# A change to a kernel

A Trainium2 kernel in raw Bass. Each change is traced through the code before it is run; then its result is given, and at the end why.

## The inputs

From the reference program:

~~~python
D_MODEL = 1024
BATCH = 1
SEQ = 512
DEPTH = 1
CHUNK = 64
Q_BLOCK = 128
N_MEM = 256
HEAD_DIM = 64
A_HEADS = 4
A_QK_DIM = HEAD_DIM
A_V_DIM = 2 * HEAD_DIM
B_HEADS = 8
B_DIM = HEAD_DIM
B_LEFT_CHUNKS = 8
B_BAND = B_LEFT_CHUNKS + 1
REL_CLIP = 128
C_HEADS = 4
C_DIM = 128
D_FF = 2816
ROPE_THETA = 10000.0
EPS = 1e-6
NEG = -1e30
N_BRANCH = 3
A_Q = A_HEADS * 2 * A_QK_DIM
A_V = A_HEADS * A_V_DIM
B_W = B_HEADS * B_DIM
C_W = C_HEADS * C_DIM
BRANCH_W = 512
IN_COLS = 2 * A_Q + A_V + 3 * B_W + C_W
_first_inputs = first_inputs
_narrow_inputs = first_inputs
MEM_LEN = 256
NSA_HEADS = 16
NSA_KV_GROUPS = 4
NSA_HPG = NSA_HEADS // NSA_KV_GROUPS
CMP_LEN = 32
CMP_STRIDE = 16
CMP_HIDDEN = 256
SEL_BLOCK = 64
SEL_TOPK = 8
WINDOW = 512
ROPE_THETA_2 = 500000.0
ROPE_DIM = HEAD_DIM // 4
RNN_WIDTH = D_MODEL
RNN_BLOCKS = 16
RNN_BLOCK_DIM = RNN_WIDTH // RNN_BLOCKS
CONV_WIDTH = 4
RGLRU_C = 8.0
XATTN_HEADS = 4
XATTN_WIDTH = XATTN_HEADS * HEAD_DIM
D_FF_2 = 4 * D_MODEL
def setup_inputs(seed=0):
    out = dict(first_inputs(seed))
    for name, value in second_inputs(seed + 1).items():
        if name != "x":
            out[name + "_2"] = value
    return out
def setup_inputs(seed=0):
    import zlib
    import numpy as np
    out = dict(_drawn_inputs(seed))
    spreads = {}
    factors = {'mem_2': 8.0,
     'g_mix_2': 8.0,
     'w_in_2': 8.0,
     'cmp_pos_k_2': 8.0,
     'cmp_pos_v_2': 64.0,
     'w_cmp_k1_2': 8.0,
     'w_cmp_k2_2': 8.0,
     'w_cmp_v1_2': 8.0,
     'w_cmp_v2_2': 8.0,
     'conv_w_2': 64.0,
     'conv_b_2': 64.0,
     'w_rg_a_2': 64.0,
     'b_rg_a_2': 64.0,
     'w_rg_i_2': 64.0,
     'b_rg_i_2': 64.0,
     'rg_lambda_2': 64.0,
     'g_mem_2': 8.0,
     'w_mem_kv_2': 8.0,
     'w_xo_2': 8.0,
     'w_o_2': 8.0,
     'g_mlp_2': 64.0,
     'g_final_2': 8.062,
     'w_up_2': 6.456,
     'w_down_2': 5.896}
    for name, (base, spread) in spreads.items():
        noise = np.random.default_rng([zlib.crc32(name.encode()), seed]).standard_normal(out[name].shape)
        drawn = base * np.exp(spread * noise) if base else spread * noise
        out[name] = __import__('jax').numpy.asarray(drawn.astype(out[name].dtype))
    for name, factor in factors.items():
        out[name] = (out[name] * factor).astype(out[name].dtype)
    return out
~~~

## The kernel

This version passes the check below. Parts that the changes do not touch are left out, as marked.

~~~python
import math
from contextlib import ExitStack
import numpy as np
import concourse.bass as bass
from concourse import mybir
F32 = mybir.dt.float32
F32R = mybir.dt.float32r
ACT = mybir.ActivationFunctionType
ALU = mybir.AluOpType
AX = mybir.AxisListType
P = 128
T = 512
# ... lines 13 to 40 left out
for _name, _n in (
    ("ident", 128), ("mask_chunk", 512), ("mask_causal", 512), ("mask_cmp", 128), ("valid", 4),
    ("pads", 4), ("pad_cap", 4),
# ... lines 44 to 48 left out
def shape_constants():
# ... lines 50 to 66 left out
    put("pads", (T - 1 - tok.T).astype(f))
# ... lines 68 to 81 left out
def build(nc, a, out, stop=None):
    ctx = ExitStack()
    with ctx:
        sem = lambda name: ctx.enter_context(nc.semaphore(name))
        top = [16512]
        peak = [0]
        def place(name, shape, dt=F32, at=None):
# ... lines 89 to 113 left out
        st = place("st", [P, 96])
# ... lines 115 to 132 left out
        def C(name):
            at, n = CST_COLS[name]
            return cst[:, at:at + n]
# ... lines 136 to 138 left out
        ident = C("ident")
# ... lines 140 to 153 left out
        QZ = [place(f"QZ{s}", [P, T]) for s in range(4)]
# ... lines 155 to 159 left out
        QT = place("QT", [P, 4, T])
# ... lines 161 to 219 left out
        dve_step, act_step = sem("dve_step"), sem("act_step")
# ... lines 221 to 328 left out
        for n, its, steps, turns, maps, groups in (("A", 2, 16, 8, 2, 2), ("B", 4, 8, 8, 2, 1), ("C", 2, 8, 8, 2, 2),
# ... lines 330 to 335 left out
        s_full, s_taken, s_masked, s_exp, s_norm = (sem(x) for x in ("s_full", "s_taken", "s_masked", "s_exp", "s_norm"))
# ... lines 337 to 339 left out
        for n, per in (("A", 26), ("B", 8), ("C", 8), ("N0", 76), ("N1", 76), ("X", 8)):
# ... lines 341 to 360 left out
                            sp.wait_ge(w_lo[s], i + S["k0"])
                        load_tile(sp, S, i, s)
                loop(sp, S["its"], body)
            for tt in range(TT):
                sp.wait_ge(out_copied, DC)
                sp.dma_start(out[0, tt * P:(tt + 1) * P, :], xin[:, tt, :]).then_inc(sp_out, 16)
            sp.wait_ge(sp_out, 16 * TT)
        def pool_squares(pool, j, first=False):
            pool.wait_ge(sq_ready, 8 * j + 1)
            pool.memset(acc[:, :], 0.0).then_inc(acc_zero, 1)
            pool.wait_ge(acc_zero, j + 1)
            with pool.Fori(0, DC // 2) as i:
                for s in range(2):
                    pool.wait_ge(sq_ready, i * 2 + (8 * j + s + 1))
                    pool.wait_ge(sq_used, i * 2 + (8 * j + s + 2))
                    pool.tensor_tensor(acc[:, :], acc[:, :], sqb[s][:, :], ALU.add).then_inc(sq_used, 1)
        @block.gpsimd
        def _(pool):
            pool.memset(ones[:, :], 1.0).then_inc(pool_cst, 1)
            pool.memset(eps[:, :], EPS).then_inc(pool_cst, 1)
            pool.memset(kcT[:, :, :], 0.0).then_inc(pool_cst, 1)
            pool.memset(vcp[:, :, :], 0.0).then_inc(pool_cst, 1)
            pool.memset(diag[:, 0, 0:2], 0.0).then_inc(sq_used, 2)
            pool_squares(pool, 0)
            if stop == "mk": return
            pool_squares(pool, 1)
            for z in range(4):
                half = slice(64, 128) if z % 2 == 0 else slice(0, 64)
                pool.wait_ge(sq_used, 2 + 16) if z == 0 else pool.wait_ge(qz_zero, z)
                pool.memset(QZ[z][half, :], 0.0).then_inc(qz_zero, 1)
            if stop in ("aq", "ak", "av", "bq"): return
            for h in range(8):
                b = bias2[h % 2]
                if h < 2:
                    pool.wait_ge(o_free, O_RING + attn_at["B"]["O0"])
                else:
                    pool.wait_ge(s_masked, attn_at["B"]["S0"] + 4 * (h - 1))
                pool.dma_start(b[:, :], a["rel"][h]).then_inc(bias_in, 16)
                pool.wait_ge(bias_in, 16 * (h + 1))
                pool.tensor_tensor(b[:, T - P:T], b[:, T - P:T], C("mask_chunk")[:, T - P:T], ALU.add).then_inc(bias_ready, 1)
            if stop in ("gate0", "wo"): return
            pool_squares(pool, NORM["ffn2"])
            pool_squares(pool, NORM["final"])
            pool_squares(pool, NORM["g_mix"])
            if stop == "kc": return
            pool.wait_ge(h_lo, 8 * (HSET["g_mix"] + 1))
            pool.dma_start(spill, xT[:, :, :].rearrange("p c t -> p (c t)")).then_inc(spilled, 16)
            for m, n in enumerate("kv"):
                pool.dma_start(w1c[m][:, :, :], a[f"w_cmp_{n}1_2"][0].rearrange("(m p) n -> p m n", p=P)).then_inc(cmp_in, 16)
                pool.dma_start(w2c[:, m, :, :], a[f"w_cmp_{n}2_2"][0].rearrange("(c p) n -> p c n", p=P)).then_inc(cmp_in, 16)
            for m in range(2):
                for g in range(4):
                    pool.wait_ge(mm_free[2 * m + g // 2], 1 + stages["kc"]["m0"][2 * m + g // 2] + 1)
                    src = kcv[64 * (g % 2):64 * (g % 2) + 64, 2 * m + g // 2, :]
                    pool.dma_start(Z[m][0:64, g, :], src).then_inc(z_in[m], 16)
                    pool.dma_start(Z[m][64:128, g, 0:T - 1], src[:, 1:T]).then_inc(z_in[m], 16)
            pool.wait_ge(vc_done, 1)
            for m in range(2):
                pool.memset(wrg[m][:, :, :], 0.0).then_inc(wrg_zero, 1)
            pool.wait_ge(wrg_zero, 2)
            for m, n in enumerate("ai"):
                w = a[f"w_rg_{n}_2"][0].rearrange("(c b) i j -> b i c j", b=2)
                for b in range(2):
                    pool.dma_start(wrg[m][64 * b:64 * b + 64, :, 64 * b:64 * b + 64], w[b]).then_inc(rg_in, 16)
            if stop in ("xr", "gr", "m1", "q"): return
            pool.wait_ge(y1_done, DC)
            for z in range(4):
                half = slice(64, 128) if z < 2 else slice(0, 64)
                pool.wait_ge(qz_zero, 4 + z)
                pool.memset(QZ2[z][half, :], 0.0).then_inc(qz_zero, 1)
            pool.wait_ge(qz_zero, 8)
            pool.memset(PTc[:, :], 0.0).then_inc(qz_zero, 1)
            if stop in ("m0", "xo", "m2g"): return
            pool.wait_ge(pv_done, PV_RING + attn_at["X"]["M0"])
            pool.wait_ge(spilled, 16)
            pool.dma_start(xT[:, :, :].rearrange("p c t -> p (c t)"), spill).then_inc(spill_back, 16)
            if stop == "wo2": return
            pool_squares(pool, NORM["g_mlp"])
            pool_squares(pool, NORM["g_final"])
        class Order:
# ... lines 441 to 448 stand in the diff
                    for i in range(n):
                        at = self.n
                        body(i)
                        assert self.n == at + per, (self.n - at, per)
                else:
                    at = self.n
                    with self.eng.Fori(0, n) as i:
                        self.i, self.per = i, per
                        body(i)
                        assert self.n == at + per, (self.n - at, per)
                    self.i, self.n = None, at + n * per
        def full(S, b, i):
            return i + (S["m0"][b] + 1)
        def free_before(S, b, i):
            return i + (S["m0"][b] + 1)
        def free_after(S, b, i):
            return i + (S["m0"][b] + 2)
        def act_split(act, S, s, i):
            if S["name"] == LAST and isinstance(i, int) and i == S["its"] - 1:
                return
            act.wait_ge(w_raw[s], i * 16 + 16 * (S["k0"] + 2))
            if S["rel"][s] is None:
                act.wait_ge(slot0_used, i + (S["s0"] + 1))
            else:
                act.wait_ge(mm_full[S["rel"][s]], full(S, S["rel"][s], i))
            act.activation(whi[s][:, :], wraw[s][:, :], ACT.Copy).then_inc(w_hi[s], 1)
        def dve_split(dve, S, s, i):
            if S["name"] == LAST and isinstance(i, int) and i == S["its"] - 1:
                return
            dve.wait_ge(w_hi[s], i + (S["k0"] + 2))
            dve.tensor_tensor(wlo[s][:, :], wraw[s][:, :], f32(whi[s][:, :]), ALU.subtract).then_inc(w_lo[s], 1)
        def last_peeled(S, eng_loop):
            if S["name"] == LAST:
                def run(body):
                    eng_loop(S["its"] - 1, body)
                    body(S["its"] - 1)
                return run
            return lambda body: eng_loop(S["its"], body)
        def step_of(kind, t):
            if kind == "A":
                return t // 8, t % 2, (t % 8) // 2
            if kind == "N":
                h, r = t // 9, t % 9
                return (h, "c", 0) if r == 0 else (h, "s" if r < 5 else "w", (r - 1) % 4)
            return t // 4, 0, t % 4
        def width(kind, m, qt):
            if m == "c":
                return 4 * NC32
            return MEM if kind in ("C", "X") else P * (qt + 1)
        def turned(kind, t):
            return kind != "A" or t % 2 == 1
        def turn_no(kind, t):
            return t // 2 if kind == "A" else t
        def last_of_map(kind, t):
            if kind == "A":
                return t // 8 if t % 8 == 7 else None
            if kind == "N":
                h, r = t // 9, t % 9
                return {0: 3 * h, 4: 3 * h + 1, 8: 3 * h + 2}.get(r)
            return t // 4 if t % 4 == 3 else None
        def pt_of(kind, m, pt):
            if kind == "N":
                return (PTc, pt[0], pt[1])[m % 3]
            return pt[m % 2]
        def group_of(kind, m):
            return m if kind in ("A", "C") else m // 6 if kind == "N" else 0
        def S_(A, i, t):
            return i * A["n"] + (A["S0"] + t)
        def T_(A, i, u):
            return i * A["turns"] + (A["T0"] + u)
        def M_(A, i, m):
            return i * A["maps"] + (A["M0"] + m)
        def O_(A, i, g):
            return i * A["groups"] + (A["O0"] + g)
        def pe_attention(pe, name, q_of, k_of, v_of):
            kind = name[0]
            A = attn_at[name]
            pt = PT2 if kind in "NX" else PT
            stage0 = A["stage0"]
            def body(i):
                pe.wait_ge(staged, i + (stage0 + 1))
                for slot in range(A["n"] + 3):
                    if slot < A["n"]:
                        t = slot
                        h, m, qt = step_of(kind, t)
                        bank = ps[4 + t % 4]
                        pe.wait_ge(s_masked, S_(A, i, t) + (1 - S_RING)) if not (isinstance(i, int) and S_(A, i, t) < S_RING) else None
                        if m == "c":
                            for q in range(TT):
                                mm = pe.matmul(bank[:, q * NC32:(q + 1) * NC32], q_of(i, h, m, q), k_of(i, h, m, NC32), start=True, stop=True)
                        else:
                            n = width(kind, m, qt)
                            mm = pe.matmul(bank[:, 0:n], q_of(i, h, m, qt), k_of(i, h, m, n), start=True, stop=True)
                        mm.then_inc(s_full, 1)
                    t = slot - 3
                    if t >= 0 and turned(kind, t):
                        h, m, qt = step_of(kind, t)
                        u = turn_no(kind, t)
                        bank = ps[u % 2]
                        pe.wait_ge(s_norm, S_(A, i, t) + 1)
                        pe.wait_ge(t_free, T_(A, i, u) + 1)
                        if m == "c":
                            for q in range(TT):
                                mm = pe.transpose(bank[0:NC32, q * P:(q + 1) * P], Sm[t % 4][:, q * NC32:(q + 1) * NC32], ident)
                        else:
# ... lines 554 to 560 stand in the diff
                        g = group_of(kind, m)
                        u = turn_no(kind, te)
                        pe.wait_ge(t_free, T_(A, i, u) + (T_RING + 1))
                        if A["groups"] == 1:
                            if m == 0:
                                pe.wait_ge(o_free, O_(A, i, g) + O_RING)
                        elif kind != "N" or m % 6 == 0:
                            pe.wait_ge(o_free, O_(A, i, g) + 1)
                        obank = ps[2 + g % 2]
                        src = pt_of(kind, m, pt)
                        mm = v_of(i, m, src, obank)
                        mm.then_inc(pv_done, 1)
                    if kind == "A" and t >= 0 and t in (11, 15):
                        h = 0 if t == 11 else 1
                        pe.wait_ge(oa_ready, i * 2 + (h + 1))
                        for q in range(TT):
                            mm = pe.transpose(ps[2 + h][:, q * P:(q + 1) * P], of32[:, q * P:(q + 1) * P], ident)
                        mm.then_inc(oa_done, 1)
            loop(pe, A["its"], body)
        def act_attention(act, name, o_to):
            kind = name[0]
            A = attn_at[name]
            pt = PT2 if kind in "NX" else PT
            def head_output(i, h):
                act.wait_ge(pv_done, M_(A, i, h) + (PV_RING + 1))
                act.wait_ge(oa_done, i * 2 + h) if not (isinstance(i, int) and i * 2 + h == 0) else None
                act.activation(of_sq[:, :], ps[2 + h][:, :], ACT.Square).then_inc(oa_sq, 1)
                act.activation(of32[:, :], ps[2 + h][:, :], ACT.Copy).then_inc(oa_sq, 1)
                act.wait_ge(oa_red, i * 2 + (h + 1))
                act.activation(st[:, 24:28], st[:, 20:24], ACT.Sqrt, bias=eps[:, 0:1], scale=1.0 / P).then_inc(oa_sd, 1)
            def head_store(i, h):
                act.wait_ge(oa_done, i * 2 + (h + 1))
                act.activation(oT[:, i * 2 + h, :], ps[2 + h][:, :], ACT.Copy, scale=gs[:, 0:1]).then_inc(o_free, 1)
            def body(i):
                for slot in range(A["n"] + 2):
                    if slot < A["n"]:
                        t = slot
                        h, m, qt = step_of(kind, t)
                        n = width(kind, m, qt)
                        act.wait_ge(s_masked, S_(A, i, t) + 1)
                        if m == "c":
                            act.activation(Sm[t % 4][:, 0:n], Sm[t % 4][:, 0:n], ACT.Exp).then_inc(s_exp, 1)
                        else:
                            if m == "w":
                                at = (52 if qt == TT - 1 else 8) + t % 4
                                act.activation(st[:, 48 + t % 4:49 + t % 4], st[:, at:at + 1], ACT.Exp)
                            act.activation(Sm[t % 4][:, 0:n], Sm[t % 4][:, 0:n], ACT.Exp, bias=st[:, 8 + t % 4:9 + t % 4],
                                           scale=-1.0, accum_out=st[:, 12 + t % 4:13 + t % 4]).then_inc(s_exp, 1)
                    t = slot - 2
                    if t >= 0 and turned(kind, t):
                        h, m, qt = step_of(kind, t)
                        u = turn_no(kind, t)
                        bank = ps[u % 2]
                        te = next(x for x in range(t, A["n"]) if last_of_map(kind, x) is not None)
                        mp = last_of_map(kind, te)
                        dst = pt_of(kind, mp, pt)
                        act.wait_ge(t_full, T_(A, i, u) + 1)
                        act.wait_ge(pv_done, M_(A, i, mp) + (PV_RING - 2 if kind == "N" else PV_RING - 1))
                        if m == "c":
                            act.activation(dst[0:NC32, :], bank[0:NC32, :], ACT.Copy).then_inc(t_free, 1)
                        else:
                            nk = width(kind, m, qt) // P
                            act.activation(dst[:, 0:nk, qt * P:(qt + 1) * P], bank[:, 0:nk * P].rearrange("p (c q) -> p c q", c=nk),
                                           ACT.Copy).then_inc(t_free, 1)
                    if kind == "A":
                        if t in (9, 15):
                            head_output(i, 0 if t == 9 else 1)
# ... lines 628 to 634 stand in the diff
                            g = group_of(kind, mp)
                            if kind == "C" or (kind == "N" and mp % 6 == 5) or (kind in "BX" and mp == 1):
                                act.wait_ge(pv_done, M_(A, i, mp) + (PV_RING + 1))
                                act.activation(o_to(i, g), ps[2 + g % 2][:, :], ACT.Copy).then_inc(o_free, 1)
            loop(act, A["its"], body)
        def dve_attention(dve, order, name, stage_in, mask_of, gate_of=None):
            kind = name[0]
# ... lines 642 to 648 stand in the diff
                        n = width(kind, m, qt)
                        s_ = Sm[t % 4]
                        dve.wait_ge(s_full, S_(A, i, t) + 1)
                        if m == "c":
                            order(dve.tensor_tensor(s_[:, 0:n], ps[4 + t % 4][:, 0:n], C("mask_cmp"), ALU.add))
                            v = s_[:, 0:n].rearrange("p (q k) -> p q k", q=TT)
                            order(dve.tensor_reduce(st[:, 32:36], v, AX.X, ALU.max))
                            dve.tensor_tensor(v, v, st[:, 32:36].unsqueeze(2).broadcast_to([P, TT, NC32]), ALU.subtract).then_inc(s_masked, 1)
                        else:
# ... lines 658 to 663 stand in the diff
                            if m == "w" and qt == TT - 1:
                                order(scored)
# ... lines 666 to 689 stand in the diff
                                                         ALU.mult, ALU.add).then_inc(s_norm, 1)
                            elif kind == "N":
                                dve.tensor_scalar(s_[:, 0:n], s_[:, 0:n], st[:, 16 + c:17 + c], gate_of(i, h, m, qt),
                                                  ALU.mult, ALU.mult).then_inc(s_norm, 1)
                            else:
                                dve.tensor_scalar(s_[:, 0:n], s_[:, 0:n], st[:, 16 + c:17 + c], None, ALU.mult).then_inc(s_norm, 1)
                                if kind == "A":
                                    dve.wait_ge(s_norm, S_(A, i, t) + 1)
                    if kind == "A" and t in (10, 15):
                        h = 0 if t == 10 else 1
                        dve.wait_ge(oa_sq, i * 4 + (2 * h + 2))
                        dve.tensor_reduce(st[:, 20:24], of_sq[:, :].rearrange("p (q d) -> p q d", q=TT), AX.X, ALU.add).then_inc(oa_red, 1)
                        dve.wait_ge(oa_sd, i * 2 + (h + 1))
                        order(dve.reciprocal(st[:, 28:32], st[:, 24:28]))
                        v = of32[:, :].rearrange("p (q d) -> p q d", q=TT)
                        dve.tensor_tensor(v, v, st[:, 28:32].unsqueeze(2).broadcast_to([P, TT, P]), ALU.mult).then_inc(oa_ready, 1)
            order.loop(A["its"], A["order"], body)
        def attention_over(eng, name):
            A = attn_at[name]
            eng.wait_ge(t_free, T_RING + A["T0"] + A["its"] * A["turns"])
            eng.wait_ge(o_free, O_RING + A["O0"] + A["its"] * A["groups"])
        def mm3(pe, o, lh, ll, rh, rl, start, stop):
            pe.matmul(o, lh, rh, start=start, stop=False)
            pe.matmul(o, lh, rl, start=False, stop=False)
            return pe.matmul(o, ll, rh, start=False, stop=stop)
        def pe_cols(pe, S, banks, rh, rl, ready, n=T, width_=P):
            def body(i):
                for s in range(2):
                    nk, nc_ = S["shp"][s]
                    pe.wait_ge(w_lo[s], i + (S["k0"] + 1))
                    for g, b in enumerate(banks[s]):
                        pe.wait_ge(mm_free[b], free_before(S, b, i))
                        for kc in range(nk):
                            at = kc * nc_ + g * P
                            if g == 0:
                                ready(pe, s, kc)
                            mm = mm3(pe, ps[b][:, 0:n], whi[s][:, at:at + P], wlo[s][:, at:at + P],
                                     rh(i, s, kc), rl(i, s, kc), kc == 0, kc == nk - 1)
                        mm.then_inc(mm_full[b], 1)
            loop(pe, S["its"], body)
        def pe_toks(pe, S, i, lh, ll, ready, tiles=TT):
            for s in range(2):
                pe.wait_ge(w_lo[s], i + (S["k0"] + 1))
                for t in range(tiles):
                    if s == 0:
                        pe.wait_ge(mm_free[t], free_before(S, t, i))
                    for k in range(4):
                        kc = 4 * s + k
                        if t == 0:
                            ready(pe, s, kc)
                        a_, b_ = lh[:, kc, t * P:(t + 1) * P], ll[:, kc, t * P:(t + 1) * P]
                        wh, wl = whi[s][:, k * 512:(k + 1) * 512], wlo[s][:, k * 512:(k + 1) * 512]
                        mm = mm3(pe, ps[t][:, :], a_, b_, wh, wl, kc == 0, kc == 7)
                    if s == 1:
                        mm.then_inc(mm_full[t], 1)
                if s == 0:
                    mm.then_inc(slot0_used, 1)
        def pe_norm(pe, name):
            j = NORM[name]
            pe.wait_ge(sq_used, 2 + 8 * (j + 1))
            for q in range(TT):
                mm = pe.matmul(ps[4][:, q:q + 1], acc[:, q * P:(q + 1) * P], ones[:, 0:1], start=True, stop=True)
            mm.then_inc(stat_full, 1)
            pe.wait_ge(diag_ready, j + 1)
            pe.matmul(ps[5][:, :], ones[:, :], diag[:, :, :].rearrange("p a b -> p (a b)"), start=True, stop=True).then_inc(rr_full, 1)
        def pe_turn(pe, name, cols, nchunks, tiles=TT, src=None):
            t0, c0 = PREP[name]
            if name == "m2":
                pe.wait_ge(mm_free[1], free_after(stages["m2"], 1, 0))
            else:
                pe.wait_ge(tok_ready, t0 + tiles)
            for c in range(nchunks):
                if c0 + c >= 4:
                    pe.wait_ge(turn_free, c0 + c - 3)
                for t in range(tiles):
                    mm = pe.transpose(ps[4 + (c0 + c) % 4][:, t * P:(t + 1) * P], cols(t, c), ident)
                mm.then_inc(turn_full, 1)
        def hset_ready(name):
            j = HSET[name]
            def ready(pe, s, kc):
# ... lines 770 to 852 left out
        def _(pe):
# ... lines 854 to 908 left out
            pe_attention(pe, "C", lambda i, h, m, q: QZ[h][:, q * P:(q + 1) * P],
                         lambda i, h, m, n: mkT[:, i * 2 + h, :], pv_c)
            attention_over(pe, "C")
# ... lines 912 to 992 left out
        def act_norm_scale(act, name):
            j = NORM[name]
            act.wait_ge(stat_full, j + 1)
            act.activation(st[:, 0:4], ps[4][:, 0:4], ACT.Sqrt, bias=eps[:, 0:1], scale=1.0 / D).then_inc(sd_ready, 1)
# ... lines 997 to 1035 left out
        def act_quad(act, name, evac, after=None):
# ... lines 1037 to 1074 left out
        def _(act):
# ... lines 1076 to 1079 left out
            for m in range(2):
                for t in range(MT):
                    order(act.activation(prod_junk[:, 0:D], memx[m][:, t, :], ACT.Square, accum_out=st[:, 64 + 2 * m + t:65 + 2 * m + t]))
                act.activation(st[:, 68 + 2 * m:70 + 2 * m], st[:, 64 + 2 * m:66 + 2 * m], ACT.Sqrt, bias=eps[:, 0:1], scale=1.0 / D).then_inc(mem_sd, 1)
# ... lines 1084 to 1140 left out
            act_attention(act, "C", lambda i, g: oT[:, i * 2 + (8 + g), :])
# ... lines 1142 to 1147 left out
            act.wait_ge(o_free, O_RING + attn_at["C"]["O0"] + 4)
# ... lines 1149 to 1303 left out
        def dve_norm_scale(dve, order, name):
            j = NORM[name]
            dve.wait_ge(sd_ready, j + 1)
            order(dve.reciprocal(st[:, 4:8], st[:, 0:4]))
            dve.tensor_tensor(diag[:, :, :], ident.unsqueeze(1).broadcast_to([P, TT, P]),
                              st[:, 4:8].unsqueeze(2).broadcast_to([P, TT, P]), ALU.mult).then_inc(diag_ready, 1)
# ... lines 1310 to 1338 left out
        def dve_down(dve, key, scale):
            S = stages[key]
            def body(i):
                for s in range(2):
# ... lines 1343 to 1345 left out
                    dve.scalar_tensor_tensor(x_, ps[2 * s][:, :], scale, x_, ALU.mult, ALU.add).then_inc(mm_free[2 * s], 1)
# ... lines 1347 to 1360 left out
        def dve_tok_norm(dve, order, name, tiles, heads, tkb, rope=None):
# ... lines 1362 to 1365 left out
            for t in range(tiles):
                dve.wait_ge(tok_sq, r0 + t + 1)
                dve.tensor_reduce(nst[:, 0, t, 0:heads], sqb[t % 2][:, :].rearrange("p (h d) -> p h d", h=heads), AX.X, ALU.add).then_inc(tok_red, 1)
            dve_split(dve, S, 1, 0)
            for t in range(tiles):
                dve.wait_ge(tok_sd, r0 + t + 1)
                order(dve.reciprocal(nst[:, 2, t, 0:heads], nst[:, 1, t, 0:heads]))
# ... lines 1373 to 1377 left out
                else:
# ... lines 1379 to 1386 left out
                    dve.tensor_tensor(v, t1, t2, ALU.add).then_inc(tok_ready, 1)
        def dve_tok_rope(dve, order, name, stage_name, i):
            S = stages[stage_name]
            for t in range(TT):
# ... lines 1391 to 1393 left out
                c_ = C("cosN")[:, 8 * t:8 * t + 8].unsqueeze(1).broadcast_to([P, 8, 8])
                s_ = C("sinN")[:, 8 * t:8 * t + 8].unsqueeze(1).broadcast_to([P, 8, 8])
                for n, (x_, f_) in enumerate(((x1, c_), (x2, s_), (x2, c_), (x1, s_))):
                    ins = dve.tensor_tensor(rn[n][:, :, :], x_, f_, ALU.mult)
                order(ins)
                dve.tensor_tensor(x1, rn[0][:, :, :], rn[1][:, :, :], ALU.subtract)
                dve.tensor_tensor(x2, rn[2][:, :, :], rn[3][:, :, :], ALU.add).then_inc(tok_ready, 1)
# ... lines 1401 to 1404 left out
        def _(dve):
            order = Order(dve, dve_step)
            for b in range(8):
                dve.memset(st[:, 80 + b:81 + b], 0.0).then_inc(mm_free[b], 1)
            dve.memset(st[:, 88:89], 0.0).then_inc(t_free, T_RING)
            dve.memset(st[:, 89:90], 0.0).then_inc(pv_done, PV_RING)
            dve.memset(st[:, 90:91], 0.0).then_inc(o_free, O_RING)
            dve.memset(st[:, 91:92], 0.0).then_inc(g_prod, 2)
# ... lines 1413 to 1418 left out
            dve.tensor_reduce(lamw[:, 0:1], V("lam", 0, 64), AX.X, ALU.add)
            dve.tensor_reduce(lamw[:, 1:2], V("lam", 128, 64), AX.X, ALU.add).then_inc(lam_sum, 1)
            for m in range(2):
                dve.wait_ge(mem_sd, m + 1)
                order(dve.reciprocal(st[:, 72 + 2 * m:74 + 2 * m], st[:, 68 + 2 * m:70 + 2 * m]))
                for t in range(MT):
                    ins = dve.tensor_scalar(memx[m][:, t, :], memx[m][:, t, :], st[:, 72 + 2 * m + t:73 + 2 * m + t], None, ALU.mult)
                ins.then_inc(mem_norm_ready, 1)
# ... lines 1427 to 1452 left out
            dve.tensor_scalar(gs[:, 3:4], lamw[:, 4:5], -LAMBDA_INIT, None, ALU.add)
            dve_norm(dve, order, "mix")
            if stop == "aq": return
            cos_, sin_ = (C(n).rearrange("p (q d) -> p q d", q=TT) for n in ("cosA", "sinA"))
# ... lines 1457 to 1472 left out
            def stage_a(i):
                for h in range(2):
                    for m in range(2):
                        r = slice(HD * m, HD * m + HD)
                        ins = dve.tensor_copy(QZ[2 * h + m][r, :], QT[r, i * 2 + h, :])
                ins.then_inc(staged, 1)
            after_turns("ak", "av")
            dve.wait_ge(qz_zero, 4)
            mask1 = lambda t, n: C("mask_chunk")[:, T - n:T]
# ... lines 1482 to 1499 left out
            def stage_c(i):
                dve.wait_ge(pv_done, M_(attn_at["C"], i, 0) + PV_RING)
                for h in range(2):
                    dve.tensor_copy(QZ[h][:, :], QT[:, i * 2 + h, :])
                    ins = dve.tensor_copy(vst[:, 2 * h:2 * h + 2, :], mv[:, :, bass.ds((i * 2 + h) * P, P)])
                ins.then_inc(staged, 1)
            dve_attention(dve, order, "C", stage_c, lambda t, n: C("mask_chunk")[:, 0:n])
# ... lines 1507 to 1513 left out
            for n in range(3):
                S = stages[f"gate{n}"]
                def body(i, S=S, n=n):
                    dve_split(dve, S, 0, i)
                    for g in range(2):
# ... lines 1519 to 1523 left out
                        if n:
                            dve.wait_ge(mm_free[2 + g], free_after(S, 2 + g, i))
                            ins = dve.tensor_tensor(yc, yc, gt[g][:, :], ALU.add)
                            if n == 2:
                                ins.then_inc(y_done, 1)
# ... lines 1529 to 1534 left out
            def resid(name):
                S = stages[name]
                def work(i, b):
                    dve.wait_ge(mm_full[b], full(S, b, i))
                    x_ = xT[:, 4 * i + b, :]
                    dve.tensor_tensor(x_, ps[b][:, :], x_, ALU.add).then_inc(mm_free[b], 1)
# ... lines 1541 to 1554 left out
            def blocks(m):
                dve.wait_ge(z_in[m], 16 * 8)
                for k in range(16):
                    if m and not k:
                        dve.wait_ge(cmp_h, 2)
                    dve.tensor_scalar(RB[:, k, :, :], Z[m][:, :, 2 * k:2 * k + 16 * (NCMP - 1) + 1:16],
                                      V("pos_k" if m == 0 else "pos_v", k), None, ALU.add).then_inc(cmp_rb, 1)
# ... lines 1562 to 1565 left out
            c_ = C("cosC")[0:NCMP, :].unsqueeze(1).broadcast_to([NCMP, 4, 8])
            s_ = C("sinC")[0:NCMP, :].unsqueeze(1).broadcast_to([NCMP, 4, 8])
            r_ = [crn[:, n, :, :] for n in range(4)]
            for n, (x_, f_) in enumerate(((x1, c_), (x2, s_), (x2, c_), (x1, s_))):
                ins = dve.tensor_tensor(r_[n], x_, f_, ALU.mult)
            order(ins)
            dve.tensor_tensor(x1, r_[0], r_[1], ALU.subtract)
            dve.tensor_tensor(x2, r_[2], r_[3], ALU.add).then_inc(cmp_rope, 1)
# ... lines 1574 to 1580 left out
            def conv(i, b):
# ... lines 1582 to 1584 left out
                order(dve.tensor_scalar(xc[:, c, :], xp[c % 2][:, 0:T], w(0), V("conv_b", c), ALU.mult, ALU.add))
                for k in range(1, 4):
                    ins = dve.scalar_tensor_tensor(xc[:, c, :], xp[c % 2][:, k:T + k], w(k), xc[:, c, :], ALU.mult, ALU.add)
                    if k < 3:
                        order(ins)
                ins.then_inc(xc_ready, 1)
            dve_quad(dve, "xr", conv)
            dve.wait_ge(sp_exp, 1)
            order(dve.tensor_scalar(L(2), L(1), 2.0, None, ALU.add))
            order(dve.reciprocal(L(3), L(2)))
            order(dve.tensor_tensor(L(2), L(1), L(3), ALU.mult))
            order(dve.tensor_tensor(L(3), L(2), L(2), ALU.mult))
            order(dve.tensor_scalar(L(4), L(3), 1.0 / 17, 1.0 / 15, ALU.mult, ALU.add))
            for k in (13, 11, 9, 7, 5, 3, 1):
                order(dve.tensor_tensor(L(4), L(4), L(3), ALU.mult))
                order(dve.tensor_scalar(L(4), L(4), 1.0 / k, None, ALU.add))
# ... lines 1601 to 1603 left out
            order(dve.tensor_tensor(L(4), L(4), L(5), ALU.add))
# ... lines 1605 to 1609 left out
            for c in range(DC):
                dve.wait_ge(rg_t, c + 1)
                order(dve.tensor_tensor(rt2[c % 2][:, :], av[:, c, :], av[:, c, :], ALU.mult))
                dve.scalar_tensor_tensor(rg[:, c, :], rt2[c % 2][:, :], 1.0, rg[:, c, :], ALU.add, ALU.mult).then_inc(rg_m2, 1)
# ... lines 1614 to 1619 left out
            for c in range(DC):
                dve.wait_ge(rg_mult, c + 1)
                order(dve.tensor_tensor(gi[:, c, :], gi[:, c, :], rg[:, c, :], ALU.mult))
                order(dve.tensor_tensor_scan(rg[:, c, :], av[:, c, :], gi[:, c, :], 0.0, ALU.mult, ALU.add))
# ... lines 1624 to 1634 left out
            order(dve.tensor_tensor(ng[:, :, 0:48:3], ng[:, :, 0:48:3], C("valid").unsqueeze(2).broadcast_to([P, TT, 16]), ALU.mult))
# ... lines 1636 to 1638 left out
            for aa in range(2):
                def stage_n(i, aa=aa):
                    for h in range(4):
                        r = slice(HD * (h // 2), HD * (h // 2) + HD)
                        ins = dve.tensor_copy(QZ2[h][r, :], q2[r, 4 * aa + 2 * i + h % 2, :])
                    ins.then_inc(staged, 1)
                def gate_of(i, h, m, qt, aa=aa):
                    col = 3 * ((2 * aa + h // 2) * 4 + 2 * i + h % 2) + "csw".index(m)
                    return ng[:, :, col] if qt is None else ng[:, qt, col:col + 1]
                dve_attention(dve, order, f"N{aa}", stage_n, lambda t, n: C("mask_causal")[:, T - n:T], gate_of)
            def stage_x(i):
                for h in range(2):
                    r = slice(HD * h, HD * h + HD)
                    ins = dve.tensor_copy(QZ2[2 * h][r, :], qx[r, i, :])
                ins.then_inc(staged, 1)
            dve_attention(dve, order, "X", stage_x, lambda t, n: C("mask_chunk")[:, 0:n])
# ... lines 1655 to 1658 left out
            def merge(S, used, src, last):
                def work(i, b):
# ... lines 1661 to 1664 left out
                    ins = dve.tensor_tensor(yacc[:, c, :], yacc[:, c, :], src[:, c, :], ALU.add)
                    if last:
                        ins.then_inc(y2_done, 1)
# ... lines 1668 to 1744 left out
~~~

## The check

Each version is built for the chip and then run in the instruction-level simulator with its race detector on. The run must end, and the outputs must be finite and agree with the reference within bounds. A version can fail by a data race, a semaphore race, a deadlock, NaN or inf, wrong values, a read of memory that it has not written, or a refusal by the build. The simulator fills memory that was never written with NaN and refuses most reads of bytes that still belong to an earlier tile.

## Change 1, to the kernel above

~~~diff
--- before.py
+++ after.py
@@ -441,8 +441,12 @@
             def __init__(self, eng, sem_):
                 self.eng, self.sem, self.n, self.i, self.per = eng, sem_, 0, None, 0
             def __call__(self, ins):
+                self.mark(ins)
+                self.settle()
+            def mark(self, ins):
                 ins.then_inc(self.sem, 1)
                 self.n += 1
+            def settle(self):
                 self.eng.wait_ge(self.sem, self.n if self.i is None else self.i * self.per + self.n)
             def loop(self, n, per, body):
                 if n < 3:
@@ -554,7 +558,7 @@
                             for kc in range(width(kind, m, qt) // P):
                                 mm = pe.transpose(bank[:, kc * P:(kc + 1) * P], Sm[t % 4][:, kc * P:(kc + 1) * P], ident)
                         mm.then_inc(t_full, 1)
-                    for te in ((t - 1, t) if t == A["n"] - 1 else (t - 1,)):
+                    for te in ((t - 2, t - 1, t) if t == A["n"] - 1 else (t - 2,)):
                         m = last_of_map(kind, te) if te >= 0 else None
                         if m is None:
                             continue
@@ -628,7 +632,7 @@
                         if t in (11, 15):
                             head_store(i, 0 if t == 11 else 1)
                     elif t >= 0:
-                        for te in ((t - 3, t - 2, t - 1, t) if t == A["n"] - 1 else (t - 3,)):
+                        for te in ((t - 4, t - 3, t - 2, t - 1, t) if t == A["n"] - 1 else (t - 4,)):
                             mp = last_of_map(kind, te) if te >= 0 else None
                             if mp is None:
                                 continue
@@ -642,7 +646,16 @@
             A = attn_at[name]
             def body(i):
                 stage_in(i)
-                for slot in range(A["n"] + 1):
+                for slot in range(A["n"] + 2):
+                    t = slot - 2
+                    if t >= 0 and step_of(kind, t)[1] != "c":
+                        h, m, qt = step_of(kind, t)
+                        c = t % 4
+                        dve.wait_ge(s_exp, S_(A, i, t) + 1)
+                        if m == "w":
+                            order(dve.scalar_tensor_tensor(st[:, 12 + c:13 + c], st[:, 48 + c:49 + c], C("pads")[:, qt:qt + 1],
+                                                           st[:, 12 + c:13 + c], ALU.mult, ALU.add))
+                        order.mark(dve.reciprocal(st[:, 16 + c:17 + c], st[:, 12 + c:13 + c]))
                     if slot < A["n"]:
                         t = slot
                         h, m, qt = step_of(kind, t)
@@ -658,6 +671,8 @@
                             if kind == "B" and qt == 0:
                                 dve.wait_ge(bias_ready, i * 2 + (t // 4 + 1))
                             dve.sem_inc(s_taken, 1)
+                            if kind == "A" and m == 0 and t >= 4:
+                                dve.wait_ge(s_norm, S_(A, i, t - 3) + 1)
                             neg_max = st[:, 8 + t % 4:9 + t % 4]
                             scored = dve.tensor_tensor_reduce(s_[:, 0:n], ps[4 + t % 4][:, 0:n], mask_of(t, n), -1.0,
                                                               0.0 if m == "w" and qt < TT - 1 else 3e38, ALU.add, ALU.min, neg_max)
@@ -666,24 +681,21 @@
                                 order(dve.tensor_scalar(st[:, 52 + t % 4:53 + t % 4], neg_max, 0.0, None, ALU.min))
                                 scored = dve.tensor_tensor(neg_max, neg_max, C("pad_cap")[:, qt:qt + 1], ALU.min)
                             scored.then_inc(s_masked, 1)
-                    t = slot - 1
+                    t = slot - 2
                     if t >= 0:
                         h, m, qt = step_of(kind, t)
                         n = width(kind, m, qt)
                         s_ = Sm[t % 4]
                         c = t % 4
-                        dve.wait_ge(s_exp, S_(A, i, t) + 1)
                         if m == "c":
+                            dve.wait_ge(s_exp, S_(A, i, t) + 1)
                             v = s_[:, 0:n].rearrange("p (q k) -> p q k", q=TT)
                             order(dve.tensor_reduce(st[:, 36:40], v, AX.X, ALU.add))
                             order(dve.reciprocal(st[:, 40:44], st[:, 36:40]))
                             order(dve.tensor_tensor(st[:, 44:48], st[:, 40:44], gate_of(i, h, m, None), ALU.mult))
                             dve.tensor_tensor(v, v, st[:, 44:48].unsqueeze(2).broadcast_to([P, TT, NC32]), ALU.mult).then_inc(s_norm, 1)
                         else:
-                            if m == "w":
-                                order(dve.scalar_tensor_tensor(st[:, 12 + c:13 + c], st[:, 48 + c:49 + c], C("pads")[:, qt:qt + 1],
-                                                               st[:, 12 + c:13 + c], ALU.mult, ALU.add))
-                            order(dve.reciprocal(st[:, 16 + c:17 + c], st[:, 12 + c:13 + c]))
+                            order.settle()
                             if kind == "A" and m == 1:
                                 order(dve.tensor_tensor(st[:, 16 + c:17 + c], st[:, 16 + c:17 + c], gs[:, 3:4], ALU.mult))
                                 dve.scalar_tensor_tensor(s_[:, 0:n], s_[:, 0:n], st[:, 16 + c:17 + c], Sm[(t - 1) % 4][:, 0:n],
~~~

### Trace

1. Diff, in order.
   - `Order.__call__` is split into `mark` (increment, count) and `settle` (wait).
   - PE: the PV matmul of a map moves from te = t-1 to te = t-2 (banks ps[2], ps[3]; `t_free`, `o_free`, `pv_done`).
   - ACT: output evacuation for kinds B, C, N, X moves from t-3 to t-4.
   - DVE: n+2 slots. Each slot starts with the reciprocal of step slot-2 (`s_exp`, st columns 12, 16, 48 + c).
   - DVE: new wait on `s_norm` before even A scores with t >= 4.
   - DVE: the normalisation of slot-2 follows the score and uses `order.settle()`. The `s_exp` wait stays there only for "c".

2. Order counts. `loop` asserts `self.n == at + per`. Per non-"c" step there was one `order(reciprocal)`. Now `order.mark(reciprocal)` adds the same one, and `settle` adds none. The "w" product and A's extra multiply each stay at one. `per` is unchanged, so the assert holds. Between mark and settle, a "w" score with qt = 3 may call `order` twice. Those waits use the higher count, and the later `settle` waits for a value already reached. Only DVE increments this semaphore, so no other increment can satisfy the wait.

3. Slots by hand on DVE, n = 8. Slots 0 and 1 score steps 0 and 1. Slot 2: reciprocal 0, score 2, norm 0. Slot 5: reciprocal 3, score 5, norm 3. Slots 8 and 9: reciprocal and norm of 6, then 7. Every step gets both parts once. h, m, qt, n and c are set again in the lower block, so the score's values do not leak.

4. Can score t overwrite Sm[t % 4] while step t-4 is still needed? For all-turned kinds, PE transposes t-4 in slot t-1 and issues score t in slot t. Matmuls complete in program order on TensorE, as the Trainium skill's TensorE page says, so `dve.wait_ge(s_full, S_(A, i, t) + 1)` covers that read. Odd A steps are covered in the same way.

5. Even A steps are not transposed. Sm[t % 4] holds step t-4, read by norm t-3 through `Sm[(t - 1) % 4]`. Step 8: its buffer 0 is read by norm 5, issued in DVE slot 7. `s_full` of 8 only implies PE slot 6's transpose of 3, so it would not cover this. The new line waits `S_(A, i, t - 3) + 1`, the count reached by norm 5. That norm is issued one slot earlier, so the wait can be met. For t = 0 and 2 of the next trip, the readers of buffers 0 and 2 are norms 13 and 15. PE waited for `s_norm` of 15 in slot 18 of the previous trip, before any new `s_full`. Closed by that wait.

6. Norm 5 also needs norm 4 finished: `dve.wait_ge(s_norm, S_(A, i, t) + 1)` follows norm 4 in slot 6. The score between them, step 7, writes buffer 3, while norm 5 touches buffers 1 and 0.

7. Statistic columns.
   - st[12+c] is written by ACT exp t. The reciprocal reads it after `s_exp`, and `settle` in slot t+2 confirms completion. ACT writes it again after `s_masked` of t+4, incremented in slot t+4, so it is ordered.
   - st[48+c] has the same chain, through the `order` on the "w" product.
   - st[8+c] is rewritten by score t+4, and `s_exp` of t was awaited in slot t+2.
   - st[16+c] is rewritten by reciprocal t+4 in slot t+6. Norm t was read before PE's transpose of t, which `s_full` of t+4 covers. For even A, the `s_norm` wait does it. Does norm t see the new reciprocal? A same-engine read-after-write is unsafe without a wait, as the Trainium skill's VectorE page warns, and `order.settle()` stands directly before the use.

8. "c" steps: the score writes st[32:36] and awaits it by `order`. The norm waits for `s_exp` itself, then uses st[36:48] with an order after each. With lag 2, two other scores come in between; they touch columns 8-11 and 52-55 only. No overlap.

9. Deadlock in the steady state. DVE slot k waits for exp k-2. ACT reaches it after copy k-5, which needs PE slot k-2, which needs norm k-5 from DVE slot k-3. PE slot k before score k needs norm k-4 (DVE slot k-2) and the copy of k-6 (ACT slot k-4) for PV te = k-6. All point to earlier slots.

10. Kind A head output. PV of map 0 (te = 7) is now at t = 9, PE slot 12. ACT slot 11 copies step 9, transposed in the same PE slot 12 just before, then waits for `pv_done`. PE slot 12 needs `s_masked` through 8, norm 9 (DVE slot 11) and copy 7 (ACT slot 9). All are available. DVE handles `t in (10, 15)` in slots 12 and 17. Slot 12 needs exp 10, score 12 and norm 10, none behind ACT's `oa_red` wait. `oa_ready` then meets PE slot 14, and `head_store` meets it at ACT slot 13. Last: norm 15 in DVE slot 17, transpose 15 in PE slot 18, copy 15 in ACT slot 17, PV of map 1, squares, `oa_ready`, transposes. It closes.

11. Do the shifted te ranges skip or repeat a map? PE, n = 8: te = 3 at t = 5, and t = 7 gives 5, 6, 7. ACT: t = 7 gives 3..7, so C evacuates maps 0 and 1 in ACT slot 9, after PV in PE slots 8 and 10. Copy 7 precedes the second wait, so PE slot 10 can run. N, n = 36: PE covers 32 at t = 34 and 33-35 at t = 35. ACT covers 30 at t = 34 and 31-35 at t = 35. Each map falls once.

12. PT reuse with later PV. In N, copy t = 10 into pt[0] waits for PV of map 1 (te = 4, PE slot 9), and ACT is then in slot 12. Copy 9 into PTc waits for map 0, PE slot 5. Copy 14 waits for map 2 (te = 8, PE slot 13) in ACT slot 16. `PV_RING - 2` asks for map mp-3. Output bank ps[2+g%2] is guarded by `o_free`: te = 17 is evacuated at ACT slot 23, after PV at PE slot 22.

13. Trip boundaries. `stage_a` rewrites QZ after `s_full` of 15, hence after all score reads. `stage_c` waits for all earlier PV. The last PV needs only norm n-1, issued before the next trip's staging. The stage function of kind B and `v_of` are left out; their lines are unaltered, and nothing is assumed of them.

14. Weighing. No operand shape or memory placement changes. The riskiest new access is the even A score over the buffer that the delayed norm t-3 reads; `dve.wait_ge(s_norm, S_(A, i, t - 3) + 1)` closes it. The next is the deferred reciprocal, closed by `order.settle()`. Every wait traced points to work that can finish. The forecast is that the version passes, with some doubt left for the omitted lines.

Verdict before the run: it passes the check (chance of passing: 90 in 100).

### Result

The version passed the check.

## Why change 1 passed

A near version failed with a data race:

~~~text
RaceCondition: Single-core race (core 0)
WRITE(Sm0_78) without proper synchronization with prior op READ(Sm0_78) which is DVE instruction #285, but this WRITE is only synchronized with DVE instructions through #284.
Prior Instruction I-11455 : DVE TensorScalarPtr wait:S[dve_step]>=39 out=[dt.float32@Sm1_79_set:[[512, 128], [1, 128]]] in=[dt.float32@Sm1_79_set:[[512, 128], [1, 128]], dt.float32@st_65_set+17:[[96, 128], [1, 1]], dt.float32@Sm0_78_set:[[512, 128], [1, 128]]] op0=AluOpType.mult reverse0=False op1=AluOpType.add reverse1=False apply_transpose=False is_tensor_scalar_addr=False is_scalar_tensor_tensor=True is_tensor_tensor_scan=False negate_second_output=False  update:S[s_norm]++1
[cut]
~~~

From that version to this one:

~~~diff
--- before.py
+++ after.py
@@ -672,4 +672,6 @@
                                 dve.wait_ge(bias_ready, i * 2 + (t // 4 + 1))
                             dve.sem_inc(s_taken, 1)
+                            if kind == "A" and m == 0 and t >= 4:
+                                dve.wait_ge(s_norm, S_(A, i, t - 3) + 1)
                             neg_max = st[:, 8 + t % 4:9 + t % 4]
                             scored = dve.tensor_tensor_reduce(s_[:, 0:n], ps[4 + t % 4][:, 0:n], mask_of(t, n), -1.0,
~~~

The delicate place is kind A, even scores. Norm t-3 (odd) also reads the even map through `Sm[(t - 1) % 4]`, the buffer that score t overwrites.

With the old lag of one slot, norm 1 was followed by norm 2 and its `dve.wait_ge(s_norm, S_(A, i, t) + 1)`, then by score 4. That wait covered norm 1.

With a lag of two, only the reciprocal of step 2, which is marked and not yet awaited, stands between slot 3's norm 1 and score 4. PE does not help: score 4 is issued before the transpose of step 1. The added `dve.wait_ge(s_norm, S_(A, i, t - 3) + 1)` closes the gap.

The near version lacks only this wait and its `if`. Its message names a read of Sm0 by an instruction that writes Sm1 and increments `s_norm`. Its 128 columns mean qt = 0, hence norm 1 or 9. The unnamed writer is therefore likely score 4 or 12, synchronised only through #284.

The deciding rule, that issue order on DVE does not satisfy the checker for a write after a read, comes from the message. The Trainium skill's VectorE page warns of same-engine read-after-write, and does not measure this write-after-read case.

The trace in hindsight. The forecast was right, and step 5 decided it: norm 5 against score 8 is the same pair type as norm 1 against score 4, and recounting PE slots 6 to 8 agrees. Step 5 did not name the old protection, norm t-2's own wait.

One false step. Step 13: "The last PV needs only norm n-1"; it also waits for ACT's copy through `t_free` and, in kinds A and C, for `o_free`. Its conclusion is unaffected.

Step 13 left the stage function of kind B and `v_of`, which are not printed, unchecked. Step 10's "`s_masked` through 8" assumes S_RING is 4, which is not printed. The pass settles these doubts for the simulator; a chip run is not run.

To carry over. When a DVE consumer is moved a slot later in a software pipeline, list every buffer it reads, including a neighbouring step's, and check that a completion wait still stands between it and the next write of each buffer.
